# A change to a kernel

A Trainium2 kernel in raw Bass. Each change is traced through the code before it is run; then its result is given, and at the end why.

## The inputs

From the reference program:

~~~python
D_MODEL = 1024
BATCH = 1
SEQ = 1024
DEPTH = 2
DEC_BATCH = 8
DEC_SEQ = 4
PAST_LEN = 8192
PAGE_SIZE = 128
MIX_W = D_MODEL
N_MIXERS = 4
BRANCH_W = MIX_W // N_MIXERS
S5_CH = 16
S5_GROUPS = BRANCH_W // S5_CH
S5_STATE = 64
HGRN_HEADS = 4
HGRN_DK = 64
HGRN_DV = BRANCH_W // HGRN_HEADS
MLSTM_HEADS = 4
MLSTM_DH = BRANCH_W // MLSTM_HEADS
RET_HEADS = 4
RET_DK = 32
RET_DV = BRANCH_W // RET_HEADS
ROPE_BASE = 10000.0
CHUNK = 64
EPS = 1e-6
LOGI_PAD = -1e30
PROJ_SIZES = (
    BRANCH_W, BRANCH_W,
    HGRN_HEADS * HGRN_DK, HGRN_HEADS * HGRN_DK, BRANCH_W, BRANCH_W,
    BRANCH_W, BRANCH_W, BRANCH_W, BRANCH_W, MLSTM_HEADS, MLSTM_HEADS, BRANCH_W,
    RET_HEADS * RET_DK, RET_HEADS * RET_DK, BRANCH_W, BRANCH_W,
)
D_IN = sum(PROJ_SIZES)
kernel_name = 'hymba_style_s5_hgrn2_mlstm_retnet_step'
~~~

The reference program's inputs, by name, type and shape:

~~~text
x_prompt: float32 [1, 1024, 1024]
x_sample: float32 [8, 4, 1024]
state_s5_re: float32 [2, 8, 16, 64]
state_s5_im: float32 [2, 8, 16, 64]
state_hgrn: float32 [2, 8, 4, 64, 64]
state_mlstm_C: float32 [2, 8, 4, 64, 64]
state_mlstm_n: float32 [2, 8, 4, 64]
state_mlstm_m: float32 [2, 8, 4]
state_ret: float32 [2, 8, 4, 32, 64]
norm_w: float32 [2, 1024]
w_in: float32 [2, 1024, 3592]
w_out: float32 [2, 1024, 1024]
final_norm_w: float32 [1024]
s5_lambda_re: float32 [2, 16, 64]
s5_lambda_im: float32 [2, 16, 64]
s5_B_re: float32 [2, 16, 64, 16]
s5_B_im: float32 [2, 16, 64, 16]
s5_C_re: float32 [2, 16, 16, 64]
s5_C_im: float32 [2, 16, 16, 64]
s5_D: float32 [2, 256]
s5_log_dt: float32 [2, 16]
s5_w_glu: float32 [2, 256, 256]
hgrn_lb_logits: float32 [2, 256]
mlstm_b_i: float32 [2, 4]
mlstm_b_f: float32 [2, 4]
~~~

## The kernel

This version passes the check below. Parts that the changes do not touch are left out, as marked.

~~~python
from contextlib import ExitStack
import numpy as np
import concourse.bass as bass
from concourse import mybir
F32 = mybir.dt.float32
F32R = mybir.dt.float32r
U8 = mybir.dt.uint8
ALU = mybir.AluOpType
ACT = mybir.ActivationFunctionType
AX = mybir.AxisListType.X
P = 128
D = 1024
KT = D // P
SEQ, DEPTH, NB, DSEQ = 1024, 2, 8, 4
# ... lines 15 to 17 left out
W = HALF + TS
WP = HALF + P
CH = 128
NCH = HALF // CH
# ... lines 22 to 35 left out
    def __init__(self, nc, ctx, name, keys, unit=1):
        self.sem = ctx.enter_context(nc.semaphore(name))
        self.name, self.unit, self.fired, self.keys = name, unit, set(), list(keys)
        self.value = {k: unit * (i + 1) for i, k in enumerate(self.keys)}
    def inc(self, key):
        assert key in self.value and key not in self.fired, (self.name, key)
        self.fired.add(key)
        return self.sem, self.unit
    def at(self, key):
        return self.sem, self.value[key]
class Chain:
    def __init__(self, nc, ctx, name):
        self.sem, self.n = ctx.enter_context(nc.semaphore(name)), 0
    def inc(self):
        self.n += 1
        return self.sem, 1
    def now(self):
        return self.sem, self.n
# ... lines 54 to 56 left out
        self.full = Signal(nc, ctx, name + "_full", uses)
        self.free = Signal(nc, ctx, name + "_free", uses)
# ... lines 59 to 67 left out
def weave(a, b):
    def groups(steps):
        out = []
        for x in steps:
            if out and (x[1] in ("A0", "A1", "P", "N", "u", "store") or x[1] is None or isinstance(x[1], tuple) and x[1][0] == "take"):
                out[-1].append(x)
            else:
                out.append([x])
        return out
    a, b = groups(a), groups(b)
    out, i, j = [], 0, 0
    while i < len(a) or j < len(b):
        if j >= len(b) or (i < len(a) and i * len(b) <= j * len(a)):
            out += a[i]
            i += 1
        else:
            out += b[j]
            j += 1
    return out
def make_plan(parts):
    passes = range(2 * DEPTH)
    def project(n, br, after=None):
        out, late = [], []
        for b in BLOCKS:
            if b[0][:2] == br and br in parts:
                ks = pieces_of_block(n, b[0])
                for k in ks:
                    out += [(("proj", n, b[0]), ("mm", k))] + late
                    late = [(("proj", n, b[0]), ("take", k))]
                late += (after or {}).get(b[0], [])
        return out + late
    def mix(n, br):
        if br not in parts:
            return []
        cs, out = range(NCH + n % 2), []
# ... lines 103 to 124 left out
        return out + [((br, n, cs[-1]), "D")]
    def norm(n):
        return [(("norm", n), t) for t in range(NCH + n % 2)]
# ... lines 128 to 137 stand in the diff
        plan += weave(head, filler + project(n, "ml", {"ml_ifg": [(("mlpre", n), None)]}))
        plan += [(("mlpre", n), "store")] if "ml" in parts else []
        plan += weave(mix(n, "ml"), project(n, "rt"))
        half = project(n, "s5", {"s5_x": s5(n, "u")})
# ... lines 142 to 155 left out
NL = len(LEVELS)
SLEV = [2, 1]
DLEV = [16, 8, 4, 2, 1]
DB = 32
CONST = {}
def constants():
    p = np.arange(P)[:, None]
    t = np.arange(P)[None, :]
    same = (np.arange(TS)[:, None] // DSEQ == np.arange(TS)[None, :] // DSEQ)
# ... lines 165 to 168 left out
    parts = {
# ... lines 170 to 181 left out
    at, cols = 0, []
    for k, a in parts.items():
        a = np.asarray(a, np.float32)
        full = np.zeros((P, a.shape[1]), np.float32)
# ... lines 186 to 189 left out
    masks = np.zeros((P, len(DLEV) * 16 + DB), np.float32)
# ... lines 191 to 207 left out
def trunk_kernel(nc, inp, out, parts=("hg", "ml", "rt", "s5")):
    plan = make_plan(parts)
    ctx = ExitStack()
    with ctx:
        def sb(name, shape, dt=F32):
            return ctx.enter_context(nc.sbuf_tensor(name, shape, dt))
        def signal(name, keys, unit=1):
            return Signal(nc, ctx, name, keys, unit)
# ... lines 216 to 224 left out
        norm_tiles = [(s[1], t) for s in steps if s[0] == "norm" for t in tiles_of(s[1])]
# ... lines 226 to 232 left out
        for s, part in plan:
# ... lines 234 to 243 left out
        bank_of = {k: i % 3 for i, k in enumerate(proj_uses)}
# ... lines 245 to 247 left out
        last_piece = {b: [k for k in pieces if k[:2] == b][-1] for b in in_blocks}
        mixes = [s for s in steps if s[0] in ("hg", "ml", "rt")]
# ... lines 250 to 252 left out
        def mix_rows(br, n):
            if br == "hg" and n % 2:
                return [8, 9]
# ... lines 256 to 265 stand in the diff
            elif s[0] == "s5" and part == "w":
                score_keys.append(s + (0,))
                upd_keys += [s + ("w",)] * odd
            elif s[0] == "s5" and part == "y":
# ... lines 270 to 292 left out
        psum = ctx.enter_context(nc.psum_tensor("psum", [P, 8, 512], F32))
        PB = [Bank(nc, ctx, f"proj{i}", [k for k in proj_uses if bank_of[k] == i], psum[:, i, :]) for i in range(3)]
        scores = Bank(nc, ctx, "scores", score_keys, psum[:, 3:5, :])
        outb = Bank(nc, ctx, "outb", mixes, psum[:, 5, :])
        aux = Bank(nc, ctx, "aux", aux_keys, psum[:, 6, :])
        upd = Bank(nc, ctx, "upd", upd_keys, psum[:, 7, :])
        const = sb("const", [P, inp["c_packed"].shape[1]])
        cm = sb("cm", [P, inp["c_masks"].shape[1]], U8)
        def C(name):
            at, rows, width = CONST[name]
            return const[0:rows, at:at + width]
        ident = C("ident")
# ... lines 305 to 329 left out
        QE = sb("QE", [P, NL, 2, CH])
# ... lines 331 to 333 left out
        lb = sb("lb", [P, 8])
        gb = sb("gb", [4, 8])
# ... lines 336 to 350 left out
        cm_wide = R1.take(inp["c_masks"].shape[1])
        R1.at = 0
        hq, hk, hcum = R1.take(2 * W), R1.take(2 * W), R1.take(2 * W)
        hv, hgate = R1.take(5, 256), R1.take(5, 256)
        at = R1.at
        E = R1.take(10, 2 * CH)
        R1.at = at
        hf, hu = R1.take(2 * W), R1.take(2 * W)
        R1.at = 0
        rq, rk = R1.take(4, W), R1.take(W)
        rv, rgate = R1.take(5, 256), R1.take(5, 256)
        at = R1.at
        rtab, rtmp = R1.take(4, W), R1.take(2, HALF)
        R1.at = at
# ... lines 365 to 370 left out
        R2.at = 0
        cB, cBb, cCn, cCT = R2.take(2, 8, 16), R2.take(2, 8, 16), R2.take(2, 2, P), R2.take(2, 8, 16)
        cV, cW = R2.take(2, 8, 9, 16), R2.take(2, 8, 8, 16)
        cE = R2.take(2, 8, 64)
        at = R2.at
        ct = [R2.take(8 * 9 * 16) for _ in range(2)]
        R2.at = at
        cWT = R2.take(8, 2, P)
        cK = cW.rearrange("p r q s c -> p (r q s c)")[0:16, :].rearrange("p (g x) -> p g x", g=16)
        R2.at = 0
        ux, U = R2.take(2, W), R2.take(16, 72)
        sG = R2.take(2, 8, 64)
        at = R2.at
        sX, sE = R2.take(2, 8, 65), R2.take(2, 8, 64)
        R2.at = at
        yT = R2.take(2, W)
        R2.at = at + 8 * 65 * 2 + 1024
        sMx = R2.take(16 * P)
        sWT, sT = sMx.rearrange("p (q r x) -> p q r x", q=8, r=2), sMx.rearrange("p (g x) -> p g x", g=16)
        at = R2.at
        sV = R2.take(2, 8, P)
        R2.at = at
        stmp = [R2.take(8, 64) for _ in range(2)]
        R2.at = at
        yg = R2.take(2, W)
        R2.at = at + 2048
# ... lines 397 to 402 stand in the diff
        gt = U.rearrange("p g b -> p (g b)")[:, 0:2 * W].rearrange("p (j w) -> p j w", j=2)
        s5c = sb("s5c", [P, DEPTH, 3, 8])
        s5v = sb("s5v", [P, 26, 16])
        s5i = sb("s5i", [P, 16], mybir.dt.int32)
        s5x = sb("s5x", [P, 2, 8])
        s5d = sb("s5d", [P, DEPTH, 2])
        s5p = sb("s5p", [P, 2, 16, 9])
        Tm = nc.dram_tensor("Tm", (DEPTH, 16, P, P), F32, kind="Internal").ap()
# ... lines 411 to 418 left out
        x2 = nc.dram_tensor("x2", (SEQ + TS, D), F32, kind="Internal").ap()
        def x_rows(x, n, t):
            return x[n % 2 * HALF + t * P:n % 2 * HALF + (t + 1) * P, :] if t < NCH else x[SEQ:SEQ + TS, :]
        def x_src(n, t):
# ... lines 423 to 429 stand in the diff
        rstd_done = signal("rstd_done", all_tiles)
# ... lines 431 to 434 left out
        whi_done = signal("whi_done", in_blocks)
        wlo_done = signal("wlo_done", in_blocks)
# ... lines 437 to 445 left out
        act_done = Chain(nc, ctx, "act_done")
        dve_done = Chain(nc, ctx, "dve_done")
# ... lines 448 to 467 left out
        y_done = signal("y_done", mixes)
# ... lines 469 to 476 left out
        last_prompt = [m for m in mixes if m[1] % 2 and m[2] == NCH - 1]
        ps_parts = {"hg": 4, "ml": 8, "rt": 1}
        ps_out = signal("ps_out", [m + (i,) for m in last_prompt for i in range(ps_parts[m[0]])], 16)
        state_zero = signal("state_zero", [(l, "hg") for l in range(DEPTH)])
# ... lines 481 to 487 stand in the diff
        set_out = signal("set_out", [s + (i,) for s in s5sets for i in range(11)], 16)
        set_zero = signal("set_zero", [(t, l) for t in range(1, 8) for l in range(DEPTH)], 16)
        s5_in = {i: signal(f"s5_in_{i}", s5n, 16) for i in ("E", "W", "G", "T", "V", "Y")}
        s5_u = signal("s5_u", [s + (i,) for s in s5n for i in range(8 + 4 * (s[1] % 2))], 16)
# ... lines 492 to 496 left out
        s5_clear = signal("s5_clear", s5n)
# ... lines 498 to 508 left out
        def before(keys, key, back=1):
# ... lines 510 to 526 left out
        def by_chunk(buf, j, at, ln, rows=slice(0, P)):
# ... lines 528 to 536 left out
        def _(sp):
# ... lines 538 to 558 left out
            def load_x(k):
                n, t = k
                if k in final_tiles:
                    src = x_rows(x2, 1, NCH) if t == 2 * NCH else x_rows(x2, t // NCH, t % NCH)
                else:
                    src = x_src(n, t)
                prev = before(all_tiles, k, 2)
                if prev is not None:
                    if prev in final_tiles:
                        sp.wait_ge(*y_out[tslot[prev]].at(prev))
                    else:
                        sp.wait_ge(*PB[bank_of[("norm",) + prev + (1,)]].full.at(("norm",) + prev + (1,)))
                sp.dma_start(xt[0:P if t != (NCH if n != "final" else 2 * NCH) else TS, tslot[k], :], src).then_inc(*xt_in[tslot[k]].inc(k))
            def stored(n):
                for s in range(3):
                    ks = [k for k in out_pieces if k[0] <= n and oslot[k] == s]
                    sp.wait_ge(*xo_out[s].at(ks[-1]))
# ... lines 576 to 605 stand in the diff
                    for ri, nm in enumerate(("re", "im")):
                        sp.dma_start(cB[:, ri], inp["s5_B_" + nm][l].rearrange("(q a) p c -> (a p) q c", a=2)).then_inc(*set_in.inc(s + (ri,)))
                        for d in range(2):
                            sp.dma_start(cCn[:, ri, :, 64 * d:64 * d + 64], inp["s5_C_" + nm][l].rearrange("(f g) c p -> (g c) f p", f=2)
                                         ).then_inc(*set_in.inc(s + (2 + 2 * ri + d,)))
# ... lines 611 to 617 stand in the diff
                    sp.dma_start(Em[l], cE.rearrange("p r q b -> p (r q b)")).then_inc(*set_out.inc(s + (0,)))
                    sp.wait_ge(*set_dve.at(s + ("V",)))
                    sp.dma_start(VTm[l].rearrange("p r q x -> p (r q) x"),
                                 cV.rearrange("p r q j c -> p (r q) (j c)")[:, :, 16:144]).then_inc(*set_out.inc(s + (1,)))
                    sp.wait_ge(*scores.free.at(s + (1,)))
# ... lines 623 to 629 stand in the diff
                    odd = n % 2
                    nt = 8 + 4 * odd
                    Wn = HALF + TS * odd
                    if n % 2 == 0:
                        sp.wait_ge(*set_out.at(("s5set", l, 10)))
                        sp.wait_ge(*set_zero.at(set_zero.keys[-1]))
                    mls = [m for m in mixes if m[0] == "ml" and m[1] == n]
                    if mls:
                        sp.wait_ge(*y_done.at(mls[-1]))
                        sp.wait_ge(*aux.full.at(mls[-1] + ("mixed",)))
# ... lines 640 to 643 left out
                    for k in [k for k in pieces if k[:2] == (n, "s5_x")]:
                        sp.wait_ge(*PB[bank_of[k]].free.at(k))
                    sp.dma_start(ud[:, 0:Wn].rearrange("(j p) w -> p j w", p=P), ux[:, :, 0:Wn]).then_inc(*s5_us.inc(s))
# ... lines 647 to 653 stand in the diff
                        for ri, nm in enumerate(("re", "im")):
                            v = inp["state_s5_" + nm][l].rearrange("b (q a) p -> (b q) (a p)", a=2)
                            sp.dma_start(state_rows[0:64, 0, ri, :], v).then_inc(*s5_xi.inc(s + (ri,)))
                    sp.dma_start(wglu, inp["s5_w_glu"][l].rearrange("(k p) c -> p k c", p=P)).then_inc(*s5_in["G"].inc(s))
                elif s[0] == "s5" and part == "y":
# ... lines 659 to 662 left out
                    sp.dma_start(sT, Tm[l].rearrange("g s x -> s g x")).then_inc(*s5_in["T"].inc(s))
# ... lines 664 to 709 left out
                            sp.wait_ge(*PB[bank_of[("norm", n, tiles_of(n)[-1], 1)]].full.at(("norm", n, tiles_of(n)[-1], 1)))
# ... lines 711 to 772 left out
                elif s[0] == "final":
# ... lines 774 to 781 left out
                    for t in ([part - 1] if part else []) + ([part] if part == 2 * NCH else []):
                        kk = ("final", t)
                        sp.wait_ge(*h_done.at(kk))
                        dst = (out["y_sample"].rearrange("b s d -> (b s) d") if t == 2 * NCH
# ... lines 786 to 791 left out
        def _(pool):
# ... lines 793 to 797 left out
            def split_low():
                b = blocks.pop(0)
                prev = before(in_blocks, b, 2)
                if prev is not None:
                    pool.wait_ge(*PB[bank_of[last_piece[prev]]].full.at(last_piece[prev]))
# ... lines 803 to 806 left out
            def power(k):
                s = tslot[k]
                pool.wait_ge(*ssq_done.at(k))
                nc.gpsimd.tensor_scalar(rstd[:, s:s + 1], ssq[:, s:s + 1], 1.0 / D, EPS, ALU.mult, ALU.add).then_inc(*pool_done.inc())
                pool.wait_ge(*pool_done.now())
                nc.gpsimd.tensor_tensor(rstd[:, s:s + 1], rstd[:, s:s + 1], epow[:, 0:1], ALU.pow).then_inc(*rstd_done.inc(k))
            for s, part in plan:
                if s[0] == "norm":
                    if part == 0:
                        power((s[1], 0))
                    if part + 1 in tiles_of(s[1]):
# ... lines 818 to 836 stand in the diff
                                            ALU.add, ALU.mult).then_inc(*pool_done.inc())
                    pool.wait_ge(*pool_done.now())
                    nc.gpsimd.tensor_tensor(rs[0:T, :], rs[0:T, :], epow[0:T, :], ALU.pow).then_inc(*rs_done.inc(s))
                elif s[0] == "final":
                    power(("final", part))
# ... lines 842 to 848 stand in the diff
                prev = before(in_blocks, b, 2)
                if prev is not None:
                    act.wait_ge(*PB[bank_of[last_piece[prev]]].full.at(last_piece[prev]))
                act.wait_ge(*wr_in[wslot[b]].at(b))
                width = BLOCK[b[1]][2]
                nc.scalar.activation(whi[:, hslot[b], :, 0:width], wraw[:, wslot[b], :, 0:width], ACT.Copy).then_inc(*whi_done.inc(b))
            def square_sum(k):
# ... lines 856 to 859 left out
                r = P if k[1] != (NCH if k[0] != "final" else 2 * NCH) else TS
                if before(all_tiles, k):
# ... lines 862 to 867 stand in the diff
            nc.scalar.activation(lb[:, 6:8], lb[:, 6:8], ACT.Exp).then_inc(*lb_exp.inc("in"))
            def take_piece(k):
                n, name = k[:2]
                bank = PB[bank_of[k]]
# ... lines 872 to 875 left out
                if k == (n, "s5_x", 0, 0):
                    mls = [m for m in mixes if m[0] == "ml" and m[1] == n]
                    if n % 2 and mls:
                        act.wait_ge(*m_out.at((n // 2, 1)))
                    if not n:
                        act.wait_ge(*set_out.at(("s5set", 0, 10)))
                act.wait_ge(*bank.full.at(k))
                if kind == "av":
                    i = th_keys.index(k)
                    if i >= 2:
                        act.wait_ge(*PB[bank_of[th_keys[i - 2]]].free.at(th_keys[i - 2]))
# ... lines 887 to 896 left out
                done = bank.free.inc(k)
# ... lines 898 to 913 left out
                elif name == "s5_x":
                    hi = min(at + ln, HALF)
                    parts_ = [(at, hi, 8, 0)] + [(HALF, W, DSEQ, HALF)] * (at + ln > HALF)
                    for a, e, tau, base in parts_:
                        size = HALF if base == 0 else TS
                        dst = ux[:, k[2], base:base + size].rearrange("p (t b) -> p t b", t=tau)[:, :, (a - base) // tau:(e - base) // tau]
# ... lines 920 to 923 left out
            for s, part in plan:
                if s[0] == "norm":
                    n, t = s[1], part
                    if t == 0:
                        if n:
                            ks = [k for k in th_keys if k[0] < n]
                            for k in ks[-2:]:
                                act.wait_ge(*PB[bank_of[k]].free.at(k))
# ... lines 932 to 935 left out
                    for g in range(2):
                        u = ("norm", n, t, g)
                        act.wait_ge(*PB[bank_of[u]].full.at(u))
                        nc.scalar.activation(hhi[:, 4 * g:4 * g + 4, t * P:t * P + r],
                                             PB[bank_of[u]].t.rearrange("p (k c) -> p k c", k=4)[:, :, 0:r],
                                             ACT.Copy).then_inc(*hhi_done.inc((n, t, g)))
                if split_after(s, part):
# ... lines 943 to 957 stand in the diff
                            for a in range(2):
                                src = aux.t[64 * a:64 * a + 64, (2 * ri + f) * P:(2 * ri + f + 1) * P].rearrange("p (q a c) -> p q a c", q=4, a=2)[:, :, a, :]
                                fin = ri == f == a == 1
                                nc.scalar.activation(cCT[64 * a:64 * a + 64, ri, 4 * f:4 * f + 4, :], src, ACT.Copy).then_inc(
                                    *(aux.free.inc(s + ("C",)) if fin else act_done.inc()))
                elif s[0] == "s5set" and part == "w":
                    for ri in range(2):
                        act.wait_ge(*scores.full.at(s + (ri,)))
                        for b in range(2):
                            nc.scalar.activation(cWT[:, 4 * b:4 * b + 4, ri, :], scores.t[:, b, :].rearrange("p (q x) -> p q x", q=4), ACT.Copy).then_inc(
                                *(scores.free.inc(s + (ri,)) if b else act_done.inc()))
                    for r in range(2):
                        act.wait_ge(*scores.full.at(s + (2 + r,)))
                        for a in range(2):
                            dst = cK.rearrange("p (q a) x -> p q a x", a=2)[:, 4 * r:4 * r + 4, a, :]
                            nc.scalar.activation(dst, scores.t[0:16, a, :].rearrange("p (q x) -> p q x", q=4), ACT.Copy).then_inc(
# ... lines 974 to 1086 left out
                elif s in mixes and part == "B0":
# ... lines 1088 to 1093 left out
                    if br == "ml":
                        nb = 1 if c < NCH else NB
                        g, sp_, em, wk, cs = (small[:, 4 * i:4 * i + 4] for i in range(5))
                        cs = small[:, 16:16 + 2 * nb]
# ... lines 1098 to 1103 left out
                        for h in range(4):
                            nc.scalar.activation(kT[0:T, h * 64:h * 64 + 64], turn[0:T, h * 64:h * 64 + 64], ACT.Copy,
                                                 scale=small[0:T, 12 + h:13 + h]).then_inc(*(aux.free.inc(tk) if h == 3 else act_done.inc()))
# ... lines 1107 to 1110 left out
                    elif br == "hg":
                        nc.scalar.activation(small[0:T, 0:4], turn[0:T, 256:260], ACT.Copy).then_inc(*act_done.inc())
                        nc.scalar.activation(kT[0:T, :], turn[0:T, 0:256], ACT.Copy).then_inc(*aux.free.inc(tk))
                    else:
                        nc.scalar.activation(kT[0:T, 0:128], turn[0:T, 0:128], ACT.Copy).then_inc(*aux.free.inc(tk))
                elif s in mixes and part == "I":
                    act.wait_ge(*upd.full.at(s + ("inter",)))
                    r = 65 if s[0] == "ml" else 64
                    nc.scalar.activation(oT[0:r, :, :], upd.t[0:r, 0:128].rearrange("p (h t) -> p h t", h=4), ACT.Copy).then_inc(*upd.free.inc(s + ("inter",)))
                elif s in mixes and part == "D":
# ... lines 1121 to 1123 left out
                    act.wait_ge(*aux.full.at(mk_))
                    nc.scalar.activation(mixT[:, mix_rows(br, n)[0]:mix_rows(br, n)[1] + 1, cols(c)],
                                         aux.t[:, 0:256].rearrange("p (j t) -> p j t", j=2)[:, :, 0:T], ACT.Copy).then_inc(*aux.free.inc(mk_))
                elif s[0] == "final":
                    square_sum(("final", part))
        @block.vector
        def _(dve):
# ... lines 1131 to 1140 stand in the diff
            nc.vector.tensor_tensor(lb[:, 6:8], lb[:, 2:4], mx, ALU.subtract).then_inc(*lb_done.inc("diff"))
            dve.wait_ge(*lb_exp.at("in"))
            nc.vector.tensor_tensor(mx, lb[:, 4:6], lb[:, 6:8], ALU.add).then_inc(*dve_done.inc())
# ... lines 1144 to 1149 stand in the diff
            def scale_rows(k):
                sl = tslot[k]
# ... lines 1152 to 1155 left out
            def take_piece(k):
# ... lines 1157 to 1162 left out
                if kind == "av":
# ... lines 1164 to 1172 left out
                    if name == "s5_g":
                        v, dst = th[:, i, 0:ln], mixT[:, k[2], at:at + ln]
                    else:
                        v, dst = th[0:ln, i, 0:256], gate_of[name[:2]][0:ln, at, :]
# ... lines 1177 to 1201 left out
            for s, part in plan:
# ... lines 1203 to 1217 left out
                elif s[0] == "proj" and part[0] == "mm":
                    n = s[1]
                    if part[1] == (n, "ml_ifg", 0):
                        if n:
                            dve.wait_ge(*y_done.at([m for m in mixes if m[1] < n and m[0] == "ml"][-1]))
                        if s5n and n < 2:
                            dve.wait_ge(*set_out.at(("s5set", n, 10)))
                        nc.vector.memset(mq, 0.0).then_inc(*dve_done.inc())
                        nc.vector.memset(mvv[:, :, :, 64:65], 1.0).then_inc(*ml_clear.inc(n))
                    if part[1] == (n, "rt_qk", 0, 0):
# ... lines 1228 to 1230 left out
                            nc.vector.memset(S_rt[:, :], 0.0).then_inc(*dve_done.inc())
                        nc.vector.memset(rq, 0.0).then_inc(*dve_done.inc())
# ... lines 1233 to 1239 stand in the diff
                    def cmul(o, a, b, t, u, conj=False, neg=False):
                        tt(t, a[0], b[0], ALU.mult)
                        tt(u, a[1], b[1], ALU.mult)
                        settle()
                        tt(o[0], t, u, ALU.subtract)
                        settle()
                        tt(t, a[0], b[1], ALU.mult)
                        tt(u, a[1], b[0], ALU.mult)
                        settle()
                        if neg:
                            nc.vector.scalar_tensor_tensor(o[1], t, -1.0, u, ALU.mult, ALU.subtract).then_inc(*dve_done.inc())
                        else:
                            tt(o[1], t, u, ALU.add)
                        settle()
                    LR, LI, DT, T2, T3, UR, UI, DEN, FR, FI, RR = (s5v[:, i, :] for i in range(11))
                    XX, PH2, SN2, CS2, E2, Q2, Z2 = (s5v[:, 12 + 2 * i:14 + 2 * i, :] for i in range(7))
# ... lines 1256 to 1263 stand in the diff
                        for piece in (0.693359375, np.log(2) - 0.693359375):
                            nc.vector.scalar_tensor_tensor(DT, T2, -piece, DT, ALU.mult, ALU.add).then_inc(*dve_done.inc())
# ... lines 1266 to 1336 left out
                        nc.vector.memset(s5p[:, 0, :, 0], 1.0).then_inc(*dve_done.inc())
                        nc.vector.memset(s5p[:, 1, :, 0], 0.0).then_inc(*dve_done.inc())
                        ts(s5p[:, 0, :, 1], UR, 1.0, None, ALU.add)
                        nc.vector.tensor_copy(s5p[:, 1, :, 1], UI).then_inc(*dve_done.inc())
                        settle()
                        for k in (1, 2, 4):
                            t, u = (x[:, 0:16 * k].rearrange("p (s k) -> p s k", k=k) for x in ct)
                            cmul((pw(0, k + 1, 2 * k + 1), pw(1, k + 1, 2 * k + 1)), (pw(0, 1, k + 1), pw(1, 1, k + 1)),
                                 tuple(pw(i, k, k + 1).broadcast_to([P, 16, k]) for i in range(2)), t, u)
                        for ll in range(DEPTH):
                            for i in range(2):
                                nc.vector.tensor_copy(s5c[:, ll, i, :], s5p[:, i, 8 * ll:8 * ll + 8, 4]).then_inc(*dve_done.inc())
# ... lines 1349 to 1357 stand in the diff
                        for k in (1, 2, 4, 8, 16, 32):
                            t, u = (x[:, 0:8 * k].rearrange("p (s k) -> p s k", k=k) for x in ct)
                            cmul((cE[:, 0, :, k:2 * k], cE[:, 1, :, k:2 * k]), (cE[:, 0, :, 0:k], cE[:, 1, :, 0:k]),
                                 tuple(cE[:, i, :, k - 1:k].broadcast_to([P, 8, k]) for i in range(2)), t, u)
# ... lines 1362 to 1372 left out
                    elif part == "v":
# ... lines 1374 to 1376 left out
                        cmul((cBb[:, 0], cBb[:, 1]), (o1(fr[:, ly], 16), o1(fi[:, ly], 16)), (cB[:, 0], cB[:, 1]), t, u)
                        dve.wait_ge(*aux.free.at(s + ("C",)))
                        pj = lambda i, lo, hi: s5p[:, i, ly, lo:hi].rearrange("p q (j o) -> p q j o", o=1).broadcast_to([P, 8, hi - lo, 16])
                        cc_ = lambda v, k: v.rearrange("p q (o c) -> p q o c", o=1).broadcast_to([P, 8, k, 16])
# ... lines 1381 to 1391 stand in the diff
                    def tt(o, a, b, op, inc=None):
                        nc.vector.tensor_tensor(o, a, b, op).then_inc(*(inc or dve_done.inc()))
                    if not odd:
                        if n:
                            dve.wait_ge(*s5_out.at(("s5", n - 1, 1, "p")))
# ... lines 1397 to 1674 left out
                elif s in mixes and part == "N":
# ... lines 1676 to 1719 left out
                    if nb == 1:
# ... lines 1721 to 1731 left out
                        dve.wait_ge(*upd.free.at(s + ("U",)))
# ... lines 1733 to 1736 left out
                    nc.vector.tensor_tensor(yf, yf, rs[0:T, :].rearrange("p (h o) -> p h o", o=1).broadcast_to([T, 4, 64]), ALU.mult).then_inc(*y_done.inc(s))
# ... lines 1738 to 1746 left out
                elif s[0] == "final":
                    dve.wait_ge(*nw_in.at("final"))
# ... lines 1749 to 1755 stand in the diff
                    for t in [part]:
                        r = chunk_len(t)
# ... lines 1758 to 1766 left out
                elif s[0] == "proj" and part[0] == "mm":
# ... lines 1768 to 1771 left out
                    for k in [part[1]]:
                        bank = PB[bank_of[k]]
                        bank.claim(pe, k)
                        if k == [q for q in pieces if q[:2] == b][0]:
                            for t in tiles_of(n):
                                for g in range(2):
                                    u = ("norm", n, t, g)
                                    pe.wait_ge(*PB[bank_of[u]].free.at(u))
                        for kt in range(KT):
                            for x, w in ((hhi, whi), (hhi, wlo), (hlo, whi)):
# ... lines 1782 to 1787 left out
                                else:
                                    c = slice(k[2] * P, k[2] * P + P) if k[2] < NCH else slice(W - P, W)
# ... lines 1790 to 1796 stand in the diff
                    for ri in range(2):
                        for f in range(2):
                            mm = nc.tensor.transpose(aux.t[:, (2 * ri + f) * P:(2 * ri + f + 1) * P], cCn[:, ri, f, :], ident)
                    mm.then_inc(*aux.full.inc(k))
# ... lines 1801 to 2010 left out
                        mm = nc.tensor.matmul(o, stt[0:T, h, 0:T], v(h), start=br == "ml", stop=True)
# ... lines 2012 to 2040 left out
                elif s in mixes and part == "D":
                    br, n, c = s
                    T = chunk_len(c)
                    pe.wait_ge(*y_done.at(s))
# ... lines 2045 to 2048 left out
                    mm.then_inc(*aux.full.inc(xk))
                elif s[0] == "out":
                    n, k = s[1], part
# ... lines 2052 to 2058 stand in the diff
                    if k[2] == 0:
                        pe.wait_ge(*wr_in[wslot[b]].at(b))
                    bank = PB[bank_of[k]]
# ... lines 2062 to 2076 left out
def kernel(**inputs):
# ... lines 2078 to 2080 left out
    packed, masks, rot = constants()
    arrays = {"c_packed": packed, "c_masks": masks, "c_rot": rot}
    arrays.update({k: np.ascontiguousarray(v) for k, v in inputs.items()})
    inp = {k: nc.dram_tensor("in_" + k, a.shape, mybir.dt.from_np(a.dtype), kind="ExternalInput").ap() for k, a in arrays.items()}
# ... lines 2085 to 2088 left out
~~~

## The check

Each version is built for the chip and then run in the instruction-level simulator with its race detector on. The run must end, and the outputs must be finite and agree with the reference within bounds. A version can fail by a data race, a semaphore race, a deadlock, NaN or inf, wrong values, a read of memory that it has not written, or a refusal by the build. The simulator fills memory that was never written with NaN and refuses most reads of bytes that still belong to an earlier tile. The race detector takes semaphore waits and drains, with what follows from them, as order. Queue order serves between TensorE's matmuls and transposes, except in the row-tile case below; on another engine it does not order a compute instruction's write after an earlier compute instruction's read, whatever the distance. It also counts as data races, when nothing orders them, two engines on one PSUM bank and 32-partition quadrant, reads included; two matmuls from different row tiles of one tiling mode into one bank and quadrant; and two Pool instructions in which different Q7 cores both read or both write the same 16 partitions, the cores being counted from each operand's start partition. A wait on an engine's compute instruction covers its earlier compute instructions. Most reads of SBUF or PSUM bytes last written under another tensor's name are refused, padding included.

## Change 1, to the kernel above

~~~diff
--- before.py
+++ after.py
@@ -128,10 +128,10 @@
     def outs(n):
         return [(("out", n), (n, b, t)) for b in range(4) for t in range(NCH + n % 2)]
     def s5set(l):
-        return [(("s5set", l), x) for x in ("c", "v", "w", "s")] if "s5" in parts else []
+        return [(("s5set", l), x) for x in ("e", "v", "w", "s")] if "s5" in parts else []
     def s5(n, stages):
         return [(("s5", n), x) for x in stages] if "s5" in parts else []
-    plan = norm(0) + weave(project(0, "hg", {"hg_f": [(("hgpre", 0), None)]}), s5set(0)[:2]) + s5set(0)[2:]
+    plan = ([(("s5set", 0), "p")] if "s5" in parts else []) + norm(0) + weave(project(0, "hg", {"hg_f": [(("hgpre", 0), None)]}), s5set(0)[:2]) + s5set(0)[2:]
     head = mix(0, "hg")
     filler = []
     for n in passes:
@@ -256,10 +256,10 @@
             return {"s5": [0, 1], "hg": [2, 3], "ml": [4, 5], "rt": [6, 7]}[br]
         def mix_order(n):
             return [k for br in ("s5", "hg", "ml", "rt") for k in mix_rows(br, n)]
-        score_keys, upd_keys, aux_keys = [], [], []
+        score_keys, upd_keys, aux_keys = [], [], [("params", -1)]
         for s, part in plan:
             odd = s[0] != "final" and s[1] % 2
-            if s[0] == "s5set" and part == "c":
+            if s[0] == "s5set" and part == "e":
                 aux_keys.append(s + ("C",))
             elif s[0] == "s5set" and part == "w":
                 score_keys += [s + (i,) for i in range(4)]
@@ -397,6 +397,8 @@
         wglu = R2.take(2, 256)
         sX0 = R2.take(2, 8, NB)
         sXf = R2.take(2, NB, 8)
+        param_rows = QE.rearrange("p l a t -> p (l a t)")[0:16, 0:5 * P].rearrange("p (k x) -> p k x", k=5)
+        dt_pairs = QE.rearrange("p l a t -> p (l a t)")[0:16, 5 * P:5 * P + 2]
         state_rows = QE.rearrange("p l a t -> p (l a t)")[:, 0:6 * P].rearrange("p (k r x) -> p k r x", k=3, r=2)
         Yall = sG.rearrange("p r q b -> p (r q b)")
         Ys = sb("Ys", [64, 16, NB])
@@ -423,7 +425,11 @@
             if n >= 2:
                 return x_rows(x1, n, t)
             return x_rows(inp["x_prompt"][0], n, t) if t < NCH else inp["x_sample"].rearrange("b s d -> (b s) d")
-        const_in = signal("const_in", range(9), 16)
+        const_in = signal("const_in", ["packed"], 16)
+        small_in = signal("small_in", ["masks", "b_i", "b_f"], 16)
+        row_in = signal("row_in", ["re", "im", "dt", "lb", "D"], 16)
+        dt_rows = signal("dt_rows", ["wide"])
+        params = signal("params", ["lb", "s5", "D"])
         nw_in = signal("nw_in", [s[1] for s in steps if s[0] == "norm"] + ["final"], 16)
         xt_in = [signal(f"xt_in{s}", [k for k in all_tiles if tslot[k] == s], 16) for s in range(2)]
         ssq_done = signal("ssq_done", all_tiles)
@@ -481,7 +487,6 @@
         s5n = [s for s in steps if s[0] == "s5"]
         s5sets = [s for s in steps if s[0] == "s5set"]
         set_in = signal("set_in", [s + (i,) for s in s5sets for i in range(6)], 16)
-        vec_in = signal("vec_in", range(9), 16)
         vec_act = signal("vec_act", ["sin"])
         vec_dve = signal("vec_dve", ["phase", "all"])
         set_dve = signal("set_dve", [s + (i,) for s in s5sets for i in ("E", "V", "W")])
@@ -576,30 +581,24 @@
             def norm_weights(n):
                 src = inp["final_norm_w"] if n == "final" else inp["norm_w"][n // 2]
                 sp.dma_start(normw[:, :], src.rearrange("(o d) -> o d", o=1).broadcast_to([P, D])).then_inc(*nw_in.inc(n))
+            sp.dma_start(dt_pairs, inp["s5_log_dt"].rearrange("l (q a) -> (l q) a", a=2)).then_inc(*row_in.inc("dt"))
+            sp.dma_start(param_rows[0:16, 0, :], inp["s5_lambda_re"].rearrange("l (q a) p -> (l q) (a p)", a=2)).then_inc(*row_in.inc("re"))
+            sp.dma_start(param_rows[0:16, 1, :], inp["s5_lambda_im"].rearrange("l (q a) p -> (l q) (a p)", a=2)).then_inc(*row_in.inc("im"))
+            sp.dma_start(param_rows[0:4, 3, :], inp["hgrn_lb_logits"].rearrange("l (j p) -> (l j) p", p=P)).then_inc(*row_in.inc("lb"))
+            sp.dma_start(param_rows[0:4, 4, :], inp["s5_D"].rearrange("l (j p) -> (l j) p", p=P)).then_inc(*row_in.inc("D"))
+            sp.dma_start(const[:, :], inp["c_packed"]).then_inc(*const_in.inc("packed"))
+            load_x((0, 0))
+            sp.dma_start(cm_wide, inp["c_masks"]).then_inc(*small_in.inc("masks"))
+            sp.dma_start(gb[:, 0:2], inp["mlstm_b_i"].rearrange("l h -> h l")).then_inc(*small_in.inc("b_i"))
+            sp.dma_start(gb[:, 2:4], inp["mlstm_b_f"].rearrange("l h -> h l")).then_inc(*small_in.inc("b_f"))
             norm_weights(0)
-            load_x((0, 0))
-            sp.dma_start(const[:, :], inp["c_packed"]).then_inc(*const_in.inc(0))
-            sp.dma_start(cm_wide, inp["c_masks"]).then_inc(*const_in.inc(1))
-            sp.dma_start(lb[:, 0:4].rearrange("p (l j) -> p l j", l=2),
-                         inp["hgrn_lb_logits"].rearrange("l (j p) -> p l j", p=P)).then_inc(*const_in.inc(2))
-            sp.dma_start(gb[:, 0:2], inp["mlstm_b_i"].rearrange("l h -> h l")).then_inc(*const_in.inc(3))
-            sp.dma_start(gb[:, 2:4], inp["mlstm_b_f"].rearrange("l h -> h l")).then_inc(*const_in.inc(4))
             load_x((0, 1))
             load_until(1)
-            if s5n:
-                v3 = lambda i: s5v[:, i, :].rearrange("p (l q) -> p l q", l=DEPTH)
-                for l in range(DEPTH):
-                    sp.dma_start(v3(0)[:, l], inp["s5_lambda_re"][l].rearrange("(q a) p -> (a p) q", a=2)).then_inc(*vec_in.inc(4 * l))
-                    sp.dma_start(v3(1)[:, l], inp["s5_lambda_im"][l].rearrange("(q a) p -> (a p) q", a=2)).then_inc(*vec_in.inc(4 * l + 1))
-                    for a in range(2):
-                        sp.dma_start(v3(2)[64 * a:64 * a + 64, l], inp["s5_log_dt"][l].rearrange("(o q a) -> a o q", a=2, o=1)[a].broadcast_to([64, 8])
-                                     ).then_inc(*vec_in.inc(4 * l + 2 + a))
-                sp.dma_start(s5d[:, :, :], inp["s5_D"].rearrange("l (j p) -> p l j", p=P)).then_inc(*vec_in.inc(8))
             def permuted(ap, t):
                 a = ap.rearrange("(g c) w -> c g w", c=16)
                 return a[:, :, t * 64:(t + 1) * 64] if t < 8 else a[:, :, HALF + (t - 8) * NB:HALF + (t - 7) * NB]
             for s, part in plan:
-                if s[0] == "s5set" and part == "c":
+                if s[0] == "s5set" and part == "e":
                     l = s[1]
                     if l:
                         sp.wait_ge(*s5_dve.at(("s5", 0, "mixed")))
@@ -611,7 +610,7 @@
                     for t in range(1, 8) if l == 0 else ():
                         z = mixT[0:16, :, :].rearrange("p k w -> p (k w)")[:, 0:16 * 16 * t].rearrange("p (g x) -> p g x", g=16)
                         for ll in range(DEPTH):
-                            sp.dma_start(Tm[ll][:, 16 * t:16 * t + 16, 0:16 * t].rearrange("g c x -> c g x"), z).then_inc(*set_zero.inc((t, ll)))
+                            sp.dma_start(Tm[ll][:, 112 - 16 * t:128 - 16 * t, 0:16 * t].rearrange("g c x -> c g x"), z).then_inc(*set_zero.inc((t, ll)))
                 elif s[0] == "s5set" and part == "s":
                     l = s[1]
                     sp.wait_ge(*set_dve.at(s + ("E",)))
@@ -623,7 +622,7 @@
                     sp.dma_start(WTm[l], cWT.rearrange("p q r x -> p (q r x)")).then_inc(*set_out.inc(s + (2,)))
                     sp.wait_ge(*scores.free.at(s + (3,)))
                     for t in range(8):
-                        T_rows = Tm[l][:, 16 * t:16 * t + 16, :].rearrange("g c x -> c g x")
+                        T_rows = Tm[l][:, 112 - 16 * t:128 - 16 * t, :].rearrange("g c x -> c g x")
                         sp.dma_start(T_rows[:, :, 16 * t:], cK[:, :, 0:P - 16 * t]).then_inc(*set_out.inc(s + (3 + t,)))
                 elif s[0] == "s5" and part == "u":
                     n, l = s[1], s[1] // 2
@@ -647,7 +646,7 @@
                     sp.wait_ge(*s5_us.at(s))
                     sp.wait_ge(*s5_clear.at(s))
                     for t in range(nt):
-                        dst = U[16 * t:16 * t + 16, :, 0:64] if t < 8 else U[16 * (t - 4):16 * (t - 3), :, 64:72]
+                        dst = U[112 - 16 * t:128 - 16 * t, :, 0:64] if t < 8 else U[16 * (11 - t):16 * (12 - t), :, 64:72]
                         sp.dma_start(dst, permuted(ud, t)).then_inc(*s5_u.inc(s + (t,)))
                     if odd:
                         sp.wait_ge(*outb.full.at([m for m in hg_mixes if m[1] == n][-1]))
@@ -818,19 +817,7 @@
                         power((s[1], part + 1))
                 if split_after(s, part):
                     split_low()
-                if s[0] == "s5" and part == "u":
-                    n = s[1]
-                    if s == s5n[0]:
-                        pool.wait_ge(*set_out.at(("s5set", 0, 10)))
-                        pool.wait_ge(*set_zero.at(set_zero.keys[-1]))
-                    k = last_piece[(n, "s5_x")]
-                    pool.wait_ge(*PB[bank_of[k]].full.at(k))
-                    mls = [m for m in mixes if m[0] == "ml" and m[1] == n]
-                    if mls:
-                        pool.wait_ge(*y_done.at(mls[-1]))
-                        pool.wait_ge(*aux.full.at(mls[-1] + ("mixed",)))
-                    nc.gpsimd.memset(U[0:64, :, 64:72], 0.0).then_inc(*s5_clear.inc(s))
-                elif s in mixes and part == "N":
+                if s in mixes and part == "N":
                     T = chunk_len(s[2])
                     pool.wait_ge(*mv_done.at(s))
                     nc.gpsimd.tensor_scalar(rs[0:T, :], mv[0:T, :, 1], EPS if s[0] == "rt" else 4 * EPS, 4.0,
@@ -842,7 +829,6 @@
         @block.scalar
         def _(act):
             act.wait_ge(*pool_setup.at("all"))
-            act.wait_ge(*const_in.at(4))
             blocks = list(in_blocks)
             def split_high():
                 b = blocks.pop(0)
@@ -862,6 +848,15 @@
                     act.wait_ge(*ssq_done.at(before(all_tiles, k)))
                 nc.scalar.activation(th[0:r, :, :].rearrange("p a b -> p (a b)"), xt[0:r, tslot[k], :], ACT.Square,
                                      accum_out=ssq[0:r, tslot[k]:tslot[k] + 1]).then_inc(*ssq_done.inc(k))
+            act.wait_ge(*row_in.at("D"))
+            nc.scalar.activation(param_rows[0:16, 2, :].rearrange("p (a x) -> p a x", a=2), dt_pairs.rearrange("p (a o) -> p a o", o=1).broadcast_to([16, 2, 64]),
+                                 ACT.Copy).then_inc(*dt_rows.inc("wide"))
+            act.wait_ge(*aux.full.at(("params", -1)))
+            nc.scalar.activation(lb[:, 0:4], aux.t[:, 48:52], ACT.Copy).then_inc(*params.inc("lb"))
+            nc.scalar.activation(s5v[:, 0:3, :], aux.t[:, 0:48].rearrange("p (k x) -> p k x", k=3), ACT.Copy).then_inc(*params.inc("s5"))
+            nc.scalar.activation(s5d[:, :, :], aux.t[:, 52:56].rearrange("p (l j) -> p l j", l=DEPTH), ACT.Copy).then_inc(*params.inc("D"))
+            act.wait_ge(*params.at("D"))
+            nc.scalar.activation(param_rows[0:1, 0, 0:1], param_rows[0:1, 0, 0:1], ACT.Copy).then_inc(*aux.free.inc(("params", -1)))
             act.wait_ge(*lb_done.at("diff"))
             nc.scalar.activation(lb[:, 4:6], lb[:, 4:6], ACT.Exp).then_inc(*act_done.inc())
             act.wait_ge(*act_done.now())
@@ -943,15 +938,16 @@
                     split_high()
                 if s[0] == "proj" and part[0] == "take":
                     take_piece(part[1])
-                elif s[0] == "s5set" and part == "c":
+                elif s[0] == "s5set" and part == "p":
+                    act.wait_ge(*const_in.at("packed"))
+                    act.wait_ge(*vec_dve.at("phase"))
+                    ph, sn, cs = (s5v[:, 14 + 2 * i:16 + 2 * i, :] for i in range(3))
+                    nc.scalar.activation(sn, ph, ACT.Sin, scale=0.5).then_inc(*act_done.inc())
+                    nc.scalar.activation(ph, ph, ACT.Abs).then_inc(*act_done.inc())
+                    act.wait_ge(*act_done.now())
+                    nc.scalar.activation(cs, ph, ACT.Sin, scale=-0.5, bias=C("halfpi")).then_inc(*vec_act.inc("sin"))
+                elif s[0] == "s5set" and part == "e":
                     l = s[1]
-                    if not l:
-                        act.wait_ge(*vec_dve.at("phase"))
-                        ph, sn, cs = (s5v[:, 14 + 2 * i:16 + 2 * i, :] for i in range(3))
-                        nc.scalar.activation(sn, ph, ACT.Sin, scale=0.5).then_inc(*act_done.inc())
-                        nc.scalar.activation(ph, ph, ACT.Abs).then_inc(*act_done.inc())
-                        act.wait_ge(*act_done.now())
-                        nc.scalar.activation(cs, ph, ACT.Sin, scale=-0.5, bias=C("halfpi")).then_inc(*vec_act.inc("sin"))
                     act.wait_ge(*aux.full.at(s + ("C",)))
                     for ri in range(2):
                         for f in range(2):
@@ -1131,10 +1127,9 @@
             keep_phase = []
             def settle():
                 dve.wait_ge(*dve_done.now())
-            dve.wait_ge(*const_in.at(4))
             mx = small[:, 32:34]
             dve.wait_ge(*pool_setup.at("all"))
-            nc.vector.tensor_copy(cm[:, :], cm_wide).then_inc(*dve_done.inc())
+            dve.wait_ge(*params.at("lb"))
             nc.vector.tensor_tensor(mx, lb[:, 0:2], lb[:, 2:4], ALU.max).then_inc(*dve_done.inc())
             settle()
             nc.vector.tensor_tensor(lb[:, 4:6], lb[:, 0:2], mx, ALU.subtract).then_inc(*dve_done.inc())
@@ -1144,6 +1139,9 @@
             settle()
             nc.vector.reciprocal(mx, mx).then_inc(*dve_done.inc())
             settle()
+            dve.wait_ge(*const_in.at("packed"))
+            dve.wait_ge(*small_in.at("b_f"))
+            nc.vector.tensor_copy(cm[:, :], cm_wide).then_inc(*dve_done.inc())
             nc.vector.tensor_tensor(lb[:, 0:2], lb[:, 6:8], mx, ALU.mult).then_inc(*dve_done.inc())
             nc.vector.tensor_tensor(lb[:, 2:4], lb[:, 4:6], mx, ALU.mult).then_inc(*lb_done.inc("all"))
             dve.wait_ge(*lb_done.at("all"))
@@ -1233,7 +1231,7 @@
                         settle()
                 elif s[0] == "proj":
                     take_piece(part[1])
-                elif s[0] == "s5set" and part in ("c", "v"):
+                elif s[0] == "s5set" and part in ("p", "e", "v"):
                     l = s[1]
                     def tt(o, a, b, op):
                         nc.vector.tensor_tensor(o, a, b, op).then_inc(*dve_done.inc())
@@ -1256,8 +1254,8 @@
                     def ts(o, a, x, y, op0, op1=None):
                         (nc.vector.tensor_scalar(o, a, x, y, op0, op1) if op1 is not None else nc.vector.tensor_scalar(o, a, x, None, op0)).then_inc(*dve_done.inc())
                         settle()
-                    if not l and part == "c":
-                        dve.wait_ge(*vec_in.at(8))
+                    if part == "p":
+                        dve.wait_ge(*params.at("D"))
                         ts(T2, DT, 1 / np.log(2), 12582912.0, ALU.mult, ALU.add)
                         ts(T2, T2, -12582912.0, -126.0, ALU.add, ALU.max)
                         ts(T2, T2, 127.0, None, ALU.min)
@@ -1349,9 +1347,10 @@
                             nc.vector.tensor_copy(s5c[:, ll, 2, :], RR[:, 8 * ll:8 * ll + 8]).then_inc(*dve_done.inc())
                         settle()
                         keep_phase[:] = [s5_phase, (FR, FI)]
+                        continue
                     (zr, zi), (fr, fi) = keep_phase
                     ly = slice(8 * l, 8 * l + 8)
-                    if part == "c":
+                    if part == "e":
                         nc.vector.tensor_copy(cE[:, 0, :, 0], zr[:, ly]).then_inc(*dve_done.inc())
                         nc.vector.tensor_scalar(cE[:, 1, :, 0], zi[:, ly], -1.0, None, ALU.mult).then_inc(*dve_done.inc())
                         settle()
@@ -1381,11 +1380,20 @@
                         t, u = (x[:, :].rearrange("p (q j c) -> p q j c", j=9, c=16) for x in ct)
                         cmul((cV[:, 0], cV[:, 1]), (pj(0, 0, 9), pj(1, 0, 9)), (cc_(cCT[:, 0], 9), cc_(cCT[:, 1], 9)), t, u, neg=True)
                         nc.vector.memset(small[0:1, 57:58], 0.0).then_inc(*set_dve.inc(s + ("V",)))
-                        for s_ in range(8):
-                            t, u = (x[:, 128 * s_:128 * s_ + 128].rearrange("p (q c) -> p q c", c=16) for x in ct)
-                            pj1 = lambda i: s5p[:, i, ly, 7 - s_:8 - s_].broadcast_to([P, 8, 16])
-                            cmul((cW[:, 0, :, s_, :], cW[:, 1, :, s_, :]), (pj1(0), pj1(1)), (cBb[:, 0], cBb[:, 1]), t, u)
+                        t, u = (x[:, 0:1024].rearrange("p (q j c) -> p q j c", j=8, c=16) for x in ct)
+                        cmul((cW[:, 0], cW[:, 1]), (pj(0, 0, 8), pj(1, 0, 8)), (cc_(cBb[:, 0], 8), cc_(cBb[:, 1], 8)), t, u)
                         nc.vector.memset(small[0:1, 57:58], 0.0).then_inc(*set_dve.inc(s + ("W",)))
+                elif s[0] == "s5" and part == "u":
+                    n = s[1]
+                    if s == s5n[0]:
+                        dve.wait_ge(*set_out.at(("s5set", 0, 10)))
+                        dve.wait_ge(*set_zero.at(set_zero.keys[-1]))
+                    k = last_piece[(n, "s5_x")]
+                    dve.wait_ge(*PB[bank_of[k]].full.at(k))
+                    mls = [m for m in mixes if m[0] == "ml" and m[1] == n]
+                    if mls:
+                        dve.wait_ge(*aux.full.at(mls[-1] + ("mixed",)))
+                    nc.vector.memset(U[64:128, :, 64:72], 0.0).then_inc(*s5_clear.inc(s))
                 elif s[0] == "s5" and part == "w":
                     n, l = s[1], s[1] // 2
                     odd = n % 2
@@ -1749,7 +1757,11 @@
                     scale_rows(("final", part))
         @block.tensor
         def _(pe):
-            pe.wait_ge(*const_in.at(4))
+            pe.wait_ge(*const_in.at("packed"))
+            pe.wait_ge(*dt_rows.at("wide"))
+            for k, (rows_, at_) in enumerate(((16, 0), (16, 16), (16, 32), (4, 48), (4, 52))):
+                mm = nc.tensor.transpose(aux.t[:, at_:at_ + rows_], param_rows[0:rows_, k, :], ident[0:rows_, 0:rows_])
+            mm.then_inc(*aux.full.inc(("params", -1)))
             pe.wait_ge(*pool_setup.at("all"))
             for s, part in plan:
                 if s[0] == "norm":
@@ -1790,7 +1802,7 @@
                                     width = BLOCK[b[1]][2]
                                     mm = nc.tensor.matmul(bank.t[:, 0:width], x[:, kt, c], w[:, sl, kt, 0:width], start=first, stop=last)
                         mm.then_inc(*bank.full.inc(k))
-                elif s[0] == "s5set" and part == "c":
+                elif s[0] == "s5set" and part == "e":
                     k = s + ("C",)
                     aux.claim(pe, k)
                     pe.wait_ge(*set_in.at(s + (5,)))
@@ -2052,7 +2064,7 @@
                     if k == outs_of(n)[0]:
                         if s5n:
                             pe.wait_ge(*s5_dve.at(("s5", n, "mixed")))
-                        done = [k for k in aux_keys if k[0] != "s5set" and k[1] <= n]
+                        done = [k for k in aux_keys if k[0] not in ("s5set", "params") and k[1] <= n]
                         if done:
                             pe.wait_ge(*aux.free.at(done[-1]))
                     b = (n, "wo", k[1])
~~~

### Trace

1. Hunks in order.
   - Plan: stage "c" becomes "e", and a stage "p" is prepended.
   - `aux_keys` starts with `("params", -1)`.
   - `param_rows` and `dt_pairs` are views of QE.
   - `const_in` splits into `const_in`, `small_in`, `row_in`, `dt_rows` and `params`; `vec_in` goes.
   - SP: the parameter DMAs become row loads; Tm and U row blocks move to `112 - 16 * t`; sample blocks to `16 * (11 - t)`.
   - Pool: loses the U memset and its waits.
   - ACT: widens dt, evacuates aux, and has its own "p" branch.
   - DVE: the wait on `const_in` is split, the cm copy moves, "p" ends in `continue`, cW is built in one cmul, and the U memset arrives.
   - PE: five transposes into aux at the start; the `done` filter excludes params.

2. Row loads. Is the view in bounds? `state_rows` already needs 768 elements of QE per partition; the new views end at 5*128+2 = 642. `row_in` has five keys worth 16..80. dt is issued first though its key is third, but the only printed wait is `row_in.at("D")` = 80, the full sum, so no partial order is relied upon. `small_in.at("b_f")` = 48 is also the full sum, and `const_in` is one DMA of 16.

3. Layout. `"l (q a) p -> (l q) (a p)"` gives 16 rows of 128. Transposed, column l*8+q on partition 64a+p is what the old per-l loads put in `s5v[:, i, :]`. dt is `[16, 2]`, broadcast to `[16, 2, 64]` in row 2: the same (a, p) order. lb is `(l j)` in columns 48..51, D in 52..55, matching `lb[:, 0:4]` and `s5d`. Values hold.

4. Startup cycle? ACT waits `row_in`, issues dt_rows; PE waits `const_in` and `dt_rows`, transposes; ACT waits `aux.full` and copies out; DVE waits `params.at("lb")` = 1 and gives `lb_done` "diff"; ACT waits that. SP waits on nothing before those loads: `load_x((0, 0))` and `(0, 1)` have no tile two back. No ring of waits.

5. Is every read of `param_rows` ordered? Row 2 is written by ACT, the others by DMA; PE waits `dt_rows`, which follows ACT's wait for 80. Transposes read `[16,128]` or `[4,128]` with a square identity of that size, fp32 in and out, all from row partition 0, so no two row tiles meet in bank 6. `aux.full` is on the last one; the Trainium skill's TensorE page states that MATMULs complete in program order.

6. The last ACT instruction rewrites `param_rows[0:1, 0, 0:1]` and gives `aux.free`. Does it collide with PE's read? ACT waited `aux.full`. Does it precede the evacuations? `act.wait_ge(*params.at("D"))` closes that. The next printed claim, `s + ("C",)`, follows params in `aux_keys`; the body of `claim` is left out. Later QE writers: DVE waits `lb_exp.at("in")`, whose increment comes after that dummy on ACT, and thus also after PE's reads.

7. The removed `act.wait_ge(*const_in.at(4))`: what does ACT lose? halfpi is covered by the new wait in "p". gb and the cm_wide bytes in R1 are now waited for only by DVE. ACT's first projection take needs `bank.full`; PE's projection follows the norm transposes, which need DVE's scaled rows, and DVE waited `small_in` and copied cm before its plan loop. A wait on an engine's compute instruction covers its earlier compute instructions, and DVE had passed its `small_in` wait before its scaled rows, so R1 and gb are ordered.

8. Moved cm copy. mx is read by the following multiplies after reciprocal and `settle()`. The overwrite of `lb[:, 0:2]` comes after the settles, and that of `lb[:, 2:4]` after `lb_exp`, which waited "diff". Ordered.

9. Stage "p". DVE waits `params.at("D")` = 3, so s5v rows 0..2 and s5d are present. DVE reaches "phase", ACT "sin", both first in the plan on both engines; no norm is needed. `continue` leaves the plan loop's iteration after `keep_phase` is set, before "e" and "v". ct lies in R2 beyond cE and is not a target of the set_in loads. PE, Pool and SP have no printed branch for "p" that would misfire. The body of `split_after` is left out.

10. Time reversal, prompt. t=0 goes to U rows 112..127, t=3 to 64..79, t=7 to 0..15. Tm rows use the same map, columns unchanged: t=0 fills 0..127 of rows 112..127; t=7 fills columns 112..127 of rows 0..15, zeros 0..111. The zero DMAs use the same rows, so the two sets are disjoint. cW formerly held power 7-s at block s; block s'=7-t now holds power s', as `pj(·, 0, 8)` writes. Consistent for W and T. Does PE take power zero from cW block 7 when building K? Those lines are left out; cBb holds it separately, so no failure is shown.

11. Samples. t=8..11 go to 48..63, 32..47, 16..31, 0..15. Power for step τ is 3-τ, the block index, as before. The unused half becomes rows 64..127, and `U[64:128, :, 64:72]` is what DVE clears. Start 64 is a quadrant boundary. The clear and the t ≥ 8 DMAs touch disjoint rows; t < 8 uses columns 0..63.

12. One cmul for cW. t, u are `[P, 8, 8, 16]` = 1024 of 1152. Shapes equal `cW[:, 0]`, `[P,8,8,16]`; `s5p` powers 0..7 exist among 9. cWT overlaps ct, but ACT writes it after `scores.full`; the final `settle()` precedes the W increment. No overlap in time appears on the printed lines.

13. U memset on DVE instead of Pool. Waits kept: `set_out`, `set_zero`, `full` of the last s5_x piece, `aux.full` "mixed". Dropped: `y_done.at(mls[-1])`. Is it still implied? PE's "D" has `pe.wait_ge(*y_done.at(s))` before the aux matmul, so "mixed" includes it; DVE's own earlier reads up to there are therefore ordered, which queue order alone would not do. Deadlock? "u" stands after the s5_x mm and the last ml D; SP waits `s5_clear` in the same step, and DVE's waits on SP are for earlier steps. No cycle.

14. The filter `k[0] not in ("s5set", "params")` keeps -1 out of the `done` list. Left-out Pool setup lines could touch QE, but nothing printed says so.

15. Forecast: no fault is found in printed lines. The riskiest new access is the U clear on DVE after the old Pool path lost its `y_done` wait; `dve.wait_ge(*aux.full.at(mls[-1] + ("mixed",)))` closes it. The unseen K matmul of the set-up and the users of QE remain as residual doubt. A pass is expected.

Verdict before the run: it passes the check (chance of passing: 77 in 100).

### Result

The version passed the check.

## Why change 1 passed

A near version failed with a data race:

~~~text
RaceCondition: Serialization hazard (Pool instruction with Q7 core 4 writing SBUF partitions 64-79 then Pool instruction with Q7 core 0 writing SBUF partitions 64-79): the earlier instruction is Pool instruction #54 and engine Pool is only synchronized with Pool instructions through #53 when the current instruction issues; two Q7 cores both reading, or both writing, the same 16 SBUF partitions at the same time can corrupt data and hang the Pool engine (seen on trn2 hardware). Make the Pool engine wait for the earlier instruction's completion before it issues the current one.
Earlier instruction:
[cut]
~~~

From that version to this one:

~~~diff
--- before.py
+++ after.py
@@ -818,17 +818,5 @@
                 if split_after(s, part):
                     split_low()
-                if s[0] == "s5" and part == "u":
-                    n = s[1]
-                    if s == s5n[0]:
-                        pool.wait_ge(*set_out.at(("s5set", 0, 10)))
-                        pool.wait_ge(*set_zero.at(set_zero.keys[-1]))
-                    k = last_piece[(n, "s5_x")]
-                    pool.wait_ge(*PB[bank_of[k]].full.at(k))
-                    mls = [m for m in mixes if m[0] == "ml" and m[1] == n]
-                    if mls:
-                        pool.wait_ge(*y_done.at(mls[-1]))
-                        pool.wait_ge(*aux.full.at(mls[-1] + ("mixed",)))
-                    nc.gpsimd.memset(U[64:128, :, 64:72], 0.0).then_inc(*s5_clear.inc(s))
-                elif s in mixes and part == "N":
+                if s in mixes and part == "N":
                     T = chunk_len(s[2])
                     pool.wait_ge(*mv_done.at(s))
@@ -1396,4 +1384,15 @@
                         cmul((cW[:, 0], cW[:, 1]), (pj(0, 0, 8), pj(1, 0, 8)), (cc_(cBb[:, 0], 8), cc_(cBb[:, 1], 8)), t, u)
                         nc.vector.memset(small[0:1, 57:58], 0.0).then_inc(*set_dve.inc(s + ("W",)))
+                elif s[0] == "s5" and part == "u":
+                    n = s[1]
+                    if s == s5n[0]:
+                        dve.wait_ge(*set_out.at(("s5set", 0, 10)))
+                        dve.wait_ge(*set_zero.at(set_zero.keys[-1]))
+                    k = last_piece[(n, "s5_x")]
+                    dve.wait_ge(*PB[bank_of[k]].full.at(k))
+                    mls = [m for m in mixes if m[0] == "ml" and m[1] == n]
+                    if mls:
+                        dve.wait_ge(*aux.full.at(mls[-1] + ("mixed",)))
+                    nc.vector.memset(U[64:128, :, 64:72], 0.0).then_inc(*s5_clear.inc(s))
                 elif s[0] == "s5" and part == "w":
                     n, l = s[1], s[1] // 2
~~~

The place most likely to break is the clear of the unused sample columns of U. Reversing time order moves it from `U[0:64, :, 64:72]` to `U[64:128, :, 64:72]`. The near version left it on Pool as `nc.gpsimd.memset(U[64:128, :, 64:72], 0.0)`.

The rule comes from the check and the message: cores are counted from the operand's start partition. With start 64, core 0 writes partitions 64-79. An earlier Pool instruction starting at partition 0 writes 64-79 with core 4. The message names exactly this: core 4, then core 0, both writing 64-79, with Pool synchronized only through #53 while the earlier instruction is #54. The old clear started at 0, so each core kept its own 16 partitions and needed no wait.

The message cuts off the pair. The second is likely the U clear, the Pool instruction that differs. The first is not printed; `power` and the `rs` operations start at partition 0, and `power` covers all partitions.

This version issues `nc.vector.memset(U[64:128, :, 64:72], 0.0)` on DVE, so no Q7 core takes part. The dropped `y_done` wait is carried by `dve.wait_ge(*aux.full.at(mls[-1] + ("mixed",)))`, since PE's part "D" waits `y_done.at(s)` first.

The trace in hindsight. The forecast was right. Step 13 decided the ordering of the moved clear and found the line that carries the lost `y_done` wait. It did not ask why the clear left Pool; step 11 noted start 64 only as a "quadrant boundary", never counting Q7 cores from it.

No printed line makes a step false. Steps 6, 9, 10 and 14 touched left-out lines: `claim`, `split_after`, the K matmul and Pool setup. Step 12's claim about ct, cWT and the final `settle()` rests partly on left-out PE lines. The pass settles those doubts for the simulator only; a run on the chip is not run.

To carry over. When a change moves the start partition of a Pool operand, recount the Q7 cores from the new start against neighbouring Pool instructions; if the work moves to another engine instead, check that every dropped wait is still implied.
